# A change to a kernel

A Trainium2 kernel in raw Bass. Each change is traced through the code before it is run; then its result is given, and at the end why.

## The inputs

From the reference program:

~~~python
D_MODEL = 1024
BATCH = 1
SEQ = 512
DEPTH = 2
DEC_BATCH = 8
DEC_SEQ = 16
PAST_LEN = 256
CHUNK = 64
N_HEADS = 8
N_KV_HEADS = 2
HEAD_DIM = 64
GQA_GROUP = N_HEADS // N_KV_HEADS
ATT_WIDTH = N_HEADS * HEAD_DIM
KV_WIDTH = N_KV_HEADS * HEAD_DIM
IDX_HEADS = 8
IDX_DIM = 32
TOPK_MAX = 256
Q_BLOCK = 128
SGU_GROUPS = 4
SGU_CHUNK = 128
SGU_WIDTH = 512
SGU_GDIM = SGU_WIDTH // SGU_GROUPS
N_GROUPS = 4
EXP_PER_GROUP = 8
EXP_TOPK = 2
EXP_HIDDEN = 128
ROPE_THETA = 10000.0
EPS = 1e-6
IN_SPLITS = (ATT_WIDTH, KV_WIDTH, KV_WIDTH, IDX_HEADS * IDX_DIM, IDX_DIM, IDX_HEADS, SGU_WIDTH, SGU_WIDTH, D_MODEL, D_MODEL)
IN_OFFSETS = tuple(int(o) for o in np.cumsum(IN_SPLITS)[:-1])
IN_COLS = int(sum(IN_SPLITS))
kernel_name = 'hybrid_dsa_sgu_hmoe_stream_step'
_drawn_inputs = setup_inputs
def setup_inputs(seed: int = 0) -> dict:
    key = jax.random.key(seed)
    ks = jax.random.split(key, 23)
    def nrm(k, shape, scale):
        return scale * jax.random.normal(k, shape, jnp.float32)
    L, D = DEPTH, D_MODEL
    return {
        'x_prompt': nrm(ks[0], (BATCH, SEQ, D), 1.0),
        'x_sample': nrm(ks[1], (DEC_BATCH, DEC_SEQ, D), 1.0),
        'cache_k': nrm(ks[2], (L, DEC_BATCH, PAST_LEN, N_KV_HEADS, HEAD_DIM), 1.0),
        'cache_v': nrm(ks[3], (L, DEC_BATCH, PAST_LEN, N_KV_HEADS, HEAD_DIM), 1.0),
        'cache_kidx': nrm(ks[4], (L, DEC_BATCH, PAST_LEN, IDX_DIM), 1.0),
        'norm1': 1.0 + nrm(ks[5], (L, D), 0.02),
        'w_in': nrm(ks[6], (L, D, IN_COLS), D ** -0.5),
        'sgu_ln_g': 1.0 + nrm(ks[7], (L, SGU_WIDTH), 0.02),
        'sgu_ln_b': nrm(ks[8], (L, SGU_WIDTH), 0.02),
        'sgu_w': nrm(ks[9], (L, SGU_GROUPS, SGU_CHUNK, SGU_CHUNK), SGU_CHUNK ** -0.5),
        'sgu_b': 1.0 + nrm(ks[10], (L, SGU_GROUPS, SGU_CHUNK), 0.1),
        'w_pa': nrm(ks[11], (L, ATT_WIDTH, D), ATT_WIDTH ** -0.5),
        'w_pb': nrm(ks[12], (L, SGU_WIDTH, D), SGU_WIDTH ** -0.5),
        'w_out': nrm(ks[13], (L, D, D), D ** -0.5),
        'norm2': 1.0 + nrm(ks[14], (L, D), 0.02),
        'w_rg': nrm(ks[15], (L, D, N_GROUPS), D ** -0.5),
        'b_rg': nrm(ks[16], (L, N_GROUPS), 0.01),
        'w_re': nrm(ks[17], (L, D, N_GROUPS * EXP_PER_GROUP), D ** -0.5),
        'b_re': nrm(ks[18], (L, N_GROUPS * EXP_PER_GROUP), 0.01),
        'w_eg': nrm(ks[19], (L, N_GROUPS, EXP_PER_GROUP, D, EXP_HIDDEN), D ** -0.5),
        'w_eu': nrm(ks[20], (L, N_GROUPS, EXP_PER_GROUP, D, EXP_HIDDEN), D ** -0.5),
        'w_ed': nrm(ks[21], (L, N_GROUPS, EXP_PER_GROUP, EXP_HIDDEN, D), EXP_HIDDEN ** -0.5),
        'final_norm': 1.0 + nrm(ks[22], (D,), 0.02),
    }
def setup_inputs(seed=0):
    import zlib
    import numpy as np
    out = dict(_drawn_inputs(seed))
    spreads = {}
    factors = {'sgu_ln_b': 2.982, 'b_rg': 2.946, 'final_norm': 2.816}
    for name, (base, spread) in spreads.items():
        noise = np.random.default_rng([zlib.crc32(name.encode()), seed]).standard_normal(out[name].shape)
        drawn = base * np.exp(spread * noise) if base else spread * noise
        out[name] = jnp.asarray(drawn.astype(out[name].dtype))
    for name, factor in factors.items():
        out[name] = (out[name] * factor).astype(out[name].dtype)
    return out
~~~

## The kernel

This version passes the check below. Parts that the changes do not touch are left out, as marked.

~~~python
from contextlib import ExitStack
import numpy as np
import concourse.bass as bass
from concourse import mybir
F32, I32, U32 = mybir.dt.float32, mybir.dt.int32, mybir.dt.uint32
ALU = mybir.AluOpType
ACT = mybir.ActivationFunctionType
AX = mybir.AxisListType
P = 128
DEPTH, D = 2, 1024
SEQ, STREAMS, FRAMES, PAST = 512, 8, 16, 256
PT = SEQ // P
NT = PT + 1
ROWS = NT * P
KD = D // P
HEADS, KV, HD = 8, 2, 64
GQ = HEADS // KV
IH, ID = 8, 32
# ... lines 19 to 21 left out
EPS = 1e-6
ATT_SCALE = HD ** -0.5
# ... lines 24 to 29 stand in the diff
TOPK_P, TOPK_S = 128, 68
KEYS = [P * (t + 1) for t in range(PT)] + [PAST + FRAMES]
MB_AT = [sum(KEYS[:t]) for t in range(NT)]
MB_W = sum(KEYS)
NEG = -3.3e38
SEL = -3.4e38
OFF = -1e30
# ... lines 37 to 49 left out
NOWHERE = 1e6
(QU, KU, IU, UU, VU, KCU, VCU, SU) = range(8)
# ... lines 52 to 58 stand in the diff
PBUF = 4
SBANK = (0, 1, 6)
PROMPT_UNITS = [(t, j, g) for t in range(PT) for j in range(GQ) for g in range(KV)]
STREAM_UNITS = [(PT, j, g) for g in range(KV) for j in range(GQ)]
ATT_UNITS = PROMPT_UNITS + STREAM_UNITS
NPU, NAU = len(PROMPT_UNITS), len(ATT_UNITS)
# ... lines 65 to 71 stand in the diff
    ctx = ExitStack()
    with ctx:
        def sb(name, shape):
            return ctx.enter_context(nc.sbuf_tensor(name, shape, F32))
        def sem(name):
            return ctx.enter_context(nc.semaphore(name))
# ... lines 78 to 80 left out
        qkv = sb("qkv", [P, NT, QKV_W])
# ... lines 82 to 88 left out
        ident = sb("ident", [P, P])
        tril = sb("tril", [P, P])
        rope_t = sb("rope_t", [P, NT, HD + ID])
        quad = sb("quad", [P, 2, P])
        pair = sb("pair", [P, 4, P])
        own = sb("own", [P, STREAMS])
        gain = sb("gain", [P, DEPTH, 2, KD])
# ... lines 96 to 109 stand in the diff
        over_new = stat[0:1, 59:60]
        qit = att[:, :, :].rearrange("p a b -> p (a b)")[:, 0:1024].rearrange("p (j r) -> p j r", j=2)
        kit = att[:, :, :].rearrange("p a b -> p (a b)")[:, 1024:1536]
        kis = att[:, :, :].rearrange("p a b -> p (a b)")[:, 1536:1536 + 2 * KEYS[PT]].rearrange(
# ... lines 114 to 117 left out
        qts = sgt_flat[:, 0:2048].rearrange("p (s j q) -> p s j q", s=4, j=GQ)
# ... lines 119 to 121 left out
        ks_rep = [sgt_flat[:, 2048:2176], sgt_flat[:, 2176:2304]]
        def score(t):
            return mb[:, MB_AT[t]:MB_AT[t] + KEYS[t]]
        probs = [scr[:, 512 * i:512 * i + 512] for i in range(PBUF)]
        probs_t = [ring[:, VCU % SLOTS, 2048 + 512 * i:2560 + 512 * i] for i in range(2)]
        relu_b = [scr[:, 0:512], scr[:, 512:1024]]
# ... lines 128 to 161 left out
        before = scr[:, 1728:1856]
        (chosen, total, base, rank, number) = (
            scr[:, P + 160 * i:P + 160 * (i + 1)].rearrange("p (t e) -> p t e", t=NT) for i in range(5))
# ... lines 165 to 172 left out
        yout = [scr[0:BR, D * z:D * (z + 1)] for z in range(YBUF)]
        xn2 = [uv[:, :, :, :].rearrange("p c t w -> p (c t w)")[:, D * t:D * (t + 1)] for t in range(NT)]
# ... lines 175 to 180 stand in the diff
        s_gain = sem("s_gain")
        s_out = sem("s_out")
        s_fin = sem("s_fin")
        s_squares = sem("s_squares")
        s_roots = sem("s_roots")
        s_fin_x = sem("s_fin_x")
        s_go = {e: sem(f"s_go_{e}") for e in ("pe", "act", "dve", "pool")}
        params, ln_loaded, wr_loaded = sem("params"), sem("ln_loaded"), sem("wr_loaded")
        kv_out, sguv_out = sem("kv_out"), sem("sguv_out")
        x_in = [sem(f"x_in{q}") for q in range(SLOTS)]
        y_out = [sem(f"y_out{z}") for z in range(YBUF)]
        x_over, y_over = sem("x_over"), sem("y_over")
# ... lines 193 to 199 stand in the diff
                 "sw_psum sw_done sg_psum sg_used sgt_psum sgt_done mg_gate mg_proj mg_sig mg_done "
# ... lines 201 to 207 stand in the diff
         sw_psum, sw_done, sg_psum, sg_used, sgt_psum, sgt_done, mg_gate, mg_proj, mg_sig, mg_done,
         mt_psum, mt_done, xo_psum, xo_done, r_psum, r_exp, r_sub, gu_psum, silu_done, h_done,
         xd_out, chosen_ready, count_psum, experts_known, onehot_ready, table_psum, table_ready,
         xin_psum, xin_ready, turn, over_free, over_sent, over_w, y_ready, y_psum, dve_chain, act_chain) = made = [sem(n) for n in names]
        combine_in = [sem(f"combine_in{t}") for t in range(NT)]
# ... lines 213 to 219 left out
        def earlier(eng):
            return eng.value_load(over_past[:, 0:1], min_val=0, max_val=16 * OVER * DEPTH)
        def next_layer(eng, key):
# ... lines 223 to 228 stand in the diff
                sp.dma_start(x[:, t, :], a["x_prompt"][0, t * P:(t + 1) * P, :]).then_inc(s_x[t], 16)
            sp.dma_start(x[:, PT, :], a["x_sample"].rearrange("b t d -> (b t) d")).then_inc(s_x[PT], 16)
            with sp.Fori(0, DEPTH) as L:
                w_in = a["w_in"][L].rearrange("(p k) c -> p k c", k=KD)
                def load(u, dst, src):
                    sp.dma_start(dst, src).then_inc(slot[u % SLOTS], 16)
                def at(u):
# ... lines 236 to 238 left out
                for u in range(16):
                    if u >= SLOTS:
                        sp.wait_ge(unit_done, u - SLOTS + 1)
# ... lines 242 to 252 left out
                    elif u == KCU:
                        for h in range(2):
                            for g in range(KV):
                                c0 = 512 * (2 * h + g)
# ... lines 257 to 269 left out
                    elif u in PABU:
                        c0 = BLK * PABU.index(u)
# ... lines 272 to 277 left out
                    else:
                        c0 = BLK * OUTU.index(u)
# ... lines 280 to 288 left out
                for q in range(SLOTS):
                    sp.wait_ge(unit_done, 13 + q)
                    expert(q, EXPERTS * L + q, slot[q])
                for t in range(NT):
                    sp.wait_ge(xn_ready, NT + t + 1)
# ... lines 294 to 299 left out
                with sp.If(sp.value_load(over_count[:, 0:1], min_val=0, max_val=OVER) != 0):
# ... lines 301 to 305 left out
                    sp.sem_inc(over_sent, 1)
                sp.wait_ge(y_psum, EXPERTS)
                for z in range(YBUF):
                    sp.wait_ge(y_out[z], 16 * (EXPERTS // YBUF) * L + (16 * (EXPERTS // YBUF) + 16))
                    sp.sem_inc(turn, 1)
                sp.wait_ge(turn, YBUF)
# ... lines 312 to 314 left out
                sp.sem_clear(range(layer_sems[0].num, layer_sems[-1].num + 1))
                for key in s_go:
                    sp.sem_inc(s_go[key], 1)
# ... lines 318 to 321 left out
            sp.dma_start(o[1].rearrange("b t d -> (b t) d"), x[:, PT, :]).then_inc(s_out, 16)
            sp.wait_ge(s_out, 16 * NT)
        @block.gpsimd
        def _(pool):
# ... lines 326 to 345 stand in the diff
                               base=0, pattern=[[-FRAMES, STREAMS]], channel_multiplier=1).then_inc(s_pool, 1)
            pool.wait_ge(s_pool, 2)
            pool.affine_select(out=own[:, :], in_=own[:, :], compare_op=ALU.is_ge, fill=0.0,
                               base=FRAMES - 1, pattern=[[FRAMES, STREAMS]], channel_multiplier=-1).then_inc(s_pool, 1)
            pool.wait_ge(s_pool, 3)
            for b in range(STREAMS):
                q = slice(FRAMES * b, FRAMES * (b + 1))
                pool.memset(quad[32 * (b % 4):32 * (b % 4) + 32, b // 4, q], 1.0).then_inc(s_pool, 1)
                pool.wait_ge(s_pool, 4 + 2 * b)
# ... lines 355 to 368 stand in the diff
                pool.dma_start(sbias[:, 0, :], a["sgu_b"][L].rearrange("g i -> i g")).then_inc(params, 16)
                for b in range(STREAMS):
                    q = slice(FRAMES * b, FRAMES * (b + 1))
                    pool.dma_start(sbias[q, 1, :], a["sgu_b"][L][:, 0:FRAMES].rearrange("g i -> i g")).then_inc(params, 16)
                    pool.dma_start(corner[q, :, :], a["sgu_w"][L][:, 0:FRAMES, 0:FRAMES].rearrange("g i j -> i g j")).then_inc(params, 16)
                for t in range(NT):
                    pool.wait_ge(rope_done, t + 1)
                    for c0, w, n in ((K0, P, 0), (V0, P, 1), (KI0, ID, 2)):
                        if t < PT:
                            dst = o[2 + n][L][0, t * P:(t + 1) * P]
                            dst = dst if n == 2 else dst.rearrange("t g d -> t (g d)")
                        else:
                            dst = o[5 + n][L]
                            dst = dst.rearrange("b t d -> (b t) d") if n == 2 else dst.rearrange("b t g d -> (b t) (g d)")
                        pool.dma_start(dst, qkv[:, t, c0:c0 + w]).then_inc(kv_out, 16)
                    dst = ki_rep[:, t * P:(t + 1) * P] if t < PT else kis_rep
                    if t == PT:
                        pool.tensor_copy(qis_rep[:, :, :, :],
                                         qkv[:, t, QI0:KI0].rearrange("p (h d) -> p h d", h=IH).unsqueeze(2).broadcast_to([P, IH, 4, ID]))
                    pool.tensor_copy(dst.rearrange("p (c d) -> p c d", c=4),
                                     over(qkv[:, t, KI0:KI0 + ID], 4, 1, [P, 4, ID])).then_inc(rep_done, 1)
# ... lines 390 to 408 stand in the diff
                pool.wait_ge(s_psum, NAU)
# ... lines 410 to 417 left out
                def gather(b, q, landed_sem):
                    pool.tensor_copy(now[0][q], table[:, 0, bass.ds(b, 1)]).then_inc(s_pool, 1)
                    pool.wait_ge(s_pool, 1)
                    pool.sem_clear(s_pool)
# ... lines 422 to 424 left out
                def scatter(b, q, z, sent_sem):
                    pool.tensor_copy(now[1][q], table[:, 1, bass.ds(b, 1)]).then_inc(s_pool, 1)
                    pool.wait_ge(s_pool, 1)
                    pool.sem_clear(s_pool)
# ... lines 429 to 456 left out
                power(rs, ss, 1.0 / D, sq_done, 2 * NT, rs_ready)
                next_layer(pool, "pool")
# ... lines 459 to 465 stand in the diff
                    pe.wait_ge(xn_ready, NT * phase + t + 1)
# ... lines 467 to 474 left out
            with pe.Fori(0, DEPTH) as L:
# ... lines 476 to 479 left out
                def project(u, t, out, w=BLK):
                    rhs = unit(u)[:, 0:KD * w].rearrange("p (k c) -> p k c", k=KD)
                    for k in range(KD):
                        mm = pe.matmul(out, xt[:, k, t * P:(t + 1) * P], rhs[:, k, :],
                                       start=(k == 0), stop=(k == KD - 1))
                    return mm
                jobs = [(u, t) for u in (QU, KU, IU, UU, VU) for t in range(NT)]
                def proj_job(n):
# ... lines 488 to 497 left out
                    if t == NT - 1 and u != IU:
                        pe.drain().then_inc(unit_done, 1)
# ... lines 500 to 509 left out
                pe.drain().then_inc(unit_done, 1)
# ... lines 511 to 513 left out
                pe.wait_ge(rep_done, NT)
# ... lines 515 to 533 left out
                for at, t in enumerate(IDX_TILES):
                    for h in range(IH):
                        m = IH * at + h
                        if m >= 4:
                            pe.wait_ge(idx_relu, m - 3)
# ... lines 539 to 549 left out
                pe.wait_ge(idx_relu, IH * len(IDX_TILES))
# ... lines 551 to 554 left out
                for j in range(GQ):
                    for t in range(PT):
                        mm = pe.transpose(banks[4 + j][:, t * P:(t + 1) * P], qkv[:, t, j * P:(j + 1) * P], idm)
                    mm.then_inc(qk_psum, 1)
                pe.wait_ge(qk_done, 1 + GQ)
# ... lines 560 to 567 stand in the diff
                        kc = unit(KCU)[:, 0:2048].rearrange("p (h g s c) -> p h g s c", h=2, g=KV, s=4)
                        for s in range(2):
                            for h in range(2):
# ... lines 571 to 581 stand in the diff
                    if g:
                        pe.drain().then_inc(unit_done, 1)
                    pe.wait_ge(qts_done, g + 1)
                def logits(n):
# ... lines 586 to 590 left out
                    out = banks[SBANK[n % len(SBANK)]][:, 0:KEYS[t]]
                    if t < PT:
                        r = slice(HD * g, HD * g + HD)
# ... lines 594 to 600 stand in the diff
                    pe.wait_ge(p_ready, n + 1)
                    if n >= 2:
                        pe.wait_ge(pt_done, n - 1)
                    blocks = range(t + 1) if t < PT else (0, 1, 3)
                    for i, c in enumerate(blocks):
# ... lines 606 to 608 left out
                def values(n):
# ... lines 610 to 621 left out
                    else:
# ... lines 623 to 626 left out
                        for b in range(STREAMS):
                            for h in range(2):
                                q0 = FRAMES * b
                                mm = pe.matmul(o_b[r, j * P + q0:j * P + q0 + FRAMES], vc[:, b, h, r],
                                               pt[:, h * P + q0:h * P + q0 + FRAMES], start=False,
                                               stop=(b == STREAMS - 1 and h == 1))
                    mm.then_inc(pv_done, 1)
                    if n == NAU - 1 or ATT_UNITS[n + 1][0] != t:
                        pe.drain().then_inc(o_psum, 1)
# ... lines 636 to 648 stand in the diff
                        values(n - 1)
                values(NAU - 1)
                pe.drain().then_inc(unit_done, 1)
                for m in range(2):
                    pe.wait_ge(swm_ready, m + 1)
                    if m == 0:
                        src = unit(SU)[:, 0:512]
                    else:
                        src = unit(SU)[:, 1024:1536]
# ... lines 658 to 660 left out
                pe.drain().then_inc(unit_done, 1)
# ... lines 662 to 679 left out
                for n in range(2 * NT):
                    c, t = divmod(n, NT)
                    b = banks[4 * (n % 2):4 * (n % 2) + 4]
                    if n >= 2:
                        pe.wait_ge(mg_done, n - 1)
# ... lines 685 to 692 stand in the diff
                    for half_, src in ((0, att), (1, sgt)):
                        for j in range(4):
                            mm = pe.matmul(b[2 + half_][:, :], src[:, j, t * P:(t + 1) * P], w[:, 4 * half_ + j, :],
# ... lines 696 to 702 stand in the diff
                    if n >= 4:
# ... lines 704 to 707 left out
                for n in range(2 * NT):
# ... lines 709 to 715 left out
                    project(OUTU[c], t, banks[4 + n % 4][:, :]).then_inc(xo_psum, 1)
                    if t == NT - 1:
                        pe.drain().then_inc(unit_done, 1)
# ... lines 719 to 743 left out
                pe.drain().then_inc(xin_psum, 1)
# ... lines 745 to 806 left out
        def _(act):
            def squares(t, junk, done):
                act.activation(junk, x[:, t, :], ACT.Square, accum_out=ss[:, t:t + 1]).then_inc(done, 1)
# ... lines 810 to 812 left out
            with act.Fori(0, DEPTH) as L:
# ... lines 814 to 830 left out
                act.activation(kis[:, :, 0:PAST], banks[0][:, :].rearrange("p (s k) -> p s k", s=2), ACT.Copy).then_inc(kx_done, 1)
                for n in range(3 * NT, 4 * NT):
                    proj_out(n)
                for i, dst in enumerate((kit, qit[:, 0, :], qit[:, 1, :])):
                    act.wait_ge(kx_psum, i + 2)
                    act.activation(dst, banks[1 + i][:, :], ACT.Copy).then_inc(kx_done, 1)
                act.wait_ge(kx_psum, 5)
                for c in range(4):
                    r = slice(ID * c, ID * c + ID)
                    src = banks[0][r, 0:P].rearrange("p (s q) -> p s q", s=2)[:, :, FRAMES * c:FRAMES * c + FRAMES]
                    ins = act.activation(kis[r, :, PAST:PAST + FRAMES], src, ACT.Copy)
                ins.then_inc(kx_done, 1)
                for at, t in enumerate(IDX_TILES):
                    for h in range(IH):
                        m = IH * at + h
                        act.wait_ge(idx_psum, m + 1)
                        if m >= 2:
                            act.wait_ge(idx_used, m - 1)
                        act.activation(relu_b[m % 2][:, 0:KEYS[t]], banks[m % 4][:, 0:KEYS[t]], ACT.Relu).then_inc(idx_relu, 1)
                    for n in V_JOBS.get(at, ()):
                        proj_out(n)
                for i, dst in enumerate([kt[:, :]] + [qt[:, j, :] for j in range(GQ)]):
# ... lines 853 to 867 stand in the diff
                    act.wait_ge(p_raw, n + 1)
                    act.activation(probs[k][:, 0:KEYS[t]], probs[k][:, 0:KEYS[t]], ACT.Exp,
                                   bias=nmx[:, k:k + 1], scale=ATT_SCALE, accum_out=den[:, k:k + 1]).then_inc(p_exp, 1)
                def probs_out(n):
# ... lines 872 to 876 left out
                    act.activation(probs_t[n % 2][:, 0:w], banks[2 + n % 2][:, 0:w], ACT.Copy).then_inc(pt_done, 1)
                def tile_out(t):
                    act.wait_ge(o_psum, t + 1)
                    act.activation(att[:, :, t * P:(t + 1) * P],
# ... lines 881 to 888 stand in the diff
                        probs_out(n - 1)
# ... lines 890 to 893 left out
                for m in range(2):
                    act.wait_ge(sw_psum, m + 1)
                    act.activation(scr[:, 512 * m:512 * m + 512], banks[6 + m][:, :], ACT.Copy).then_inc(sw_done, 1)
                for t in range(NT):
                    act.wait_ge(sgt_psum, t + 1)
                    act.activation(sgt[:, :, t * P:(t + 1) * P],
                                   banks[4 + t % 4][:, :].rearrange("p (g q) -> p g q", g=SG), ACT.Copy).then_inc(sgt_done, 1)
                for n in range(2 * NT):
# ... lines 902 to 904 left out
                    for m in range(2):
                        c0 = 1024 * (n % 2) + 512 * m
                        ins = act.activation(scr[:, c0:c0 + 512], banks[4 * (n % 2) + m][:, :], ACT.Sigmoid)
                    ins.then_inc(mg_sig, 1)
                for n in range(2 * NT):
                    t, hf = divmod(n, 2)
                    act.wait_ge(mt_psum, n + 1)
                    act.activation(xt[:, 4 * hf:4 * hf + 4, t * P:(t + 1) * P],
                                   banks[n % 4][:, :].rearrange("p (k q) -> p k q", k=4), ACT.Copy).then_inc(mt_done, 1)
# ... lines 914 to 921 left out
                act.drain().then_inc(y_ready, 2)
# ... lines 923 to 940 left out
                with act.If(act.value_load(over_count[:, 0:1], min_val=0, max_val=OVER) != 0):
                    sent = earlier(act)
                    with act.Fori(0, OVER) as v:
                        silu(v + EXPERTS, 0)
                        act.wait_ge(y_out[0], 16 * (EXPERTS // YBUF) * L + (16 * (EXPERTS // YBUF) + 16))
                        act.sem_inc(over_free, 1)
                        act.wait_ge(y_over, sent + (16 * v + 16))
                        results(v + EXPERTS, 0)
                for t in range(NT):
                    act.wait_ge(x_new, t + 1)
# ... lines 951 to 953 left out
        def _(dve):
            V = nc.vector
            count = [0]
            def then(ins):
                count[0] += 1
                ins.then_inc(dve_chain, 1)
                dve.wait_ge(dve_chain, count[0])
            def rows(phase, t):
                if phase == 0 and t >= 2:
                    dve.wait_ge(xt_psum, 2 * (t - 1))
                V.tensor_scalar(xn2[t] if phase else xn[t % 2], x[:, t, :], rs[:, t:t + 1], None, ALU.mult).then_inc(xn_ready, 1)
# ... lines 965 to 972 left out
            def rotate(t, c0, heads, d, table):
                h2 = d // 2
                src = qkv[:, t, c0:c0 + heads * d].rearrange("p (h a i) -> p h a i", a=2, i=h2)
# ... lines 976 to 980 left out
                for z in range(2):
                    V.tensor_tensor(t1[:, :, z, :], src[:, :, z, :], over(cos, heads, 1, bc), ALU.mult)
                    ins = V.tensor_tensor(t2[:, :, z, :], src[:, :, 1 - z, :], over(sin, heads, 1, bc), ALU.mult)
# ... lines 984 to 998 stand in the diff
                then(V.tensor_tensor(e8, e8, w16e[:, :, 0:NE], ALU.mult))
                then(V.tensor_reduce(esum, e8, AX.X, ALU.add))
# ... lines 1001 to 1008 left out
            def dispatch(L):
# ... lines 1010 to 1035 left out
                src, dst, step = need, scan_a, 1
                while step < EXPERTS:
                    V.tensor_copy(dst[:, 0:step], src[:, 0:step])
                    then(V.tensor_tensor(dst[:, step:], src[:, step:], src[:, :EXPERTS - step], ALU.add))
                    src, dst, step = dst, (scan_b if dst is scan_a else scan_a), 2 * step
# ... lines 1041 to 1074 left out
                V.nop().then_inc(table_ready, 1)
                gates()
# ... lines 1077 to 1083 stand in the diff
                count[0] = 0
                rows(0, 0)
                rows(0, 1)
                for t in range(NT):
                    rows_transposed(0, t, L)
# ... lines 1089 to 1094 stand in the diff
                    k_all = HEADS + KV
                    rotate(t, 0, k_all, HD, rope_t[:, t, 0:HD])
                    rotate(t, QI0, IH + 1, ID, rope_t[:, t, HD:HD + ID])
                    V.tensor_scalar(qkv[:, t, WI0:QKV_W], qkv[:, t, WI0:QKV_W], IH ** -0.5, None,
                                    ALU.mult).then_inc(rope_done, 1)
                for j in range(2):
                    dve.wait_ge(kx_psum, 6 + j)
                    for s in range(2):
                        ins = V.tensor_tensor(qis[:, s, 4 * j:4 * j + 4, :],
                                              banks[1 + j][:, :].rearrange("p (h q) -> p h q", h=4),
                                              over(quad[:, s, :], 4, 1, [P, 4, P]), ALU.mult)
                    ins.then_inc(qis_done, 1)
                V.memset(score(0)[:, :], 0.0).then_inc(dve_chain, 1)
                count[0] += 1
# ... lines 1109 to 1130 stand in the diff
                        if i == 0:
                            dve.wait_ge(proj_free, 5 * NT)
# ... lines 1133 to 1148 left out
                    else:
                        V.tensor_tensor(v, v, ln_b, ALU.add).then_inc(ln_done, 1)
                def masked_logits(n):
# ... lines 1152 to 1158 stand in the diff
                        ins.then_inc(qts_done, 1)
                    k = n % PBUF
# ... lines 1161 to 1163 left out
                    then(V.tensor_tensor_reduce(out=probs[k][:, 0:KEYS[t]], in0=banks[SBANK[n % len(SBANK)]][:, 0:KEYS[t]], in1=score(t),
                                                scale=1.0, scalar=NEG, op0=ALU.add, op1=ALU.max,
# ... lines 1166 to 1211 left out
                for n in range(2 * NT):
# ... lines 1213 to 1220 left out
                    if n == 2 * NT - 1:
                        dve.wait_ge(rows_sent, 1)
                    V.tensor_tensor(uv[:, c, t, :], t1, t2, ALU.add).then_inc(mg_done, 1)
# ... lines 1224 to 1347 left out
~~~

## The check

Each version is built for the chip and then run in the instruction-level simulator with its race detector on. The run must end, and the outputs must be finite and agree with the reference within bounds. A version can fail by a data race, a semaphore race, a deadlock, NaN or inf, wrong values, a read of memory that it has not written, or a refusal by the build. The simulator fills memory that was never written with NaN and refuses most reads of bytes that still belong to an earlier tile.

## Change 1, to the kernel above

~~~diff
--- before.py
+++ after.py
@@ -24,6 +24,7 @@
 COLS = 4136
 K0, V0, QI0, KI0, WI0 = 512, 640, 768, 1024, 1056
 QKV_W = 1064
+SK0 = (0, QI0)
 Q_REP = 272
 U0, VS0, GA0, GB0 = 1064, 1576, 2088, 3112
 BLK = 512
@@ -52,7 +53,7 @@
 GAU, GBU, PABU = (8, 11), (9, 12), (10, 13)
 OUTU = (14, 15)
 IDX_TILES = (3, 2, 1, 4)
-V_JOBS = {0: range(4 * NT, 4 * NT + 3), 1: range(4 * NT + 3, 5 * NT)}
+V_JOBS = {1: range(4 * NT, 4 * NT + 3), 3: range(4 * NT + 3, 5 * NT)}
 UNIT_DMAS = {u: 1 for u in range(16)} | {IU: 3, KCU: 4, VCU: 2, PABU[0]: 4, PABU[1]: 4}
 def landed(u):
     return 16 * sum(UNIT_DMAS[v] for v in range(u + 1) if v % SLOTS == u % SLOTS)
@@ -65,7 +66,7 @@
 LN_FROM = 2 * NT + 2
 LOOK = 3
 QUERIES_AT = {NPU: 0, NPU + GQ: 1}
-KEYS_AT = {NPU - 10: ((0, 0),), NPU - 8: ((0, 1),), NPU - 6: ((0, 2),), NPU + 1: ((1, 0), (1, 1), (1, 2))}
+KEYS_AT = {NPU - 24 + 3 * i: divmod(i, 3) for i in range(6)}
 def over(ap, n, axis, shape):
     return ap.unsqueeze(axis).broadcast_to(shape)
 def build(nc, a, o):
@@ -96,14 +97,14 @@
         rbias = sb("rbias", [P, NG + EXPERTS])
         sbias = sb("sbias", [P, 2, SG])
         corner = sb("corner", [P, SG, FRAMES])
-        stat = sb("stat", [P, 76])
+        stat = sb("stat", [P, 92])
         ss, rs = stat[:, 0:5], stat[:, 5:10]
         mx, nmx, den, rden = (stat[:, 60 + PBUF * i:60 + PBUF * (i + 1)] for i in range(4))
         moments = stat[:, 18:28].rearrange("p (t c) -> p t c", c=2)
         lrs = stat[:, 28:33]
         half = stat[:, 33:38]
         bns = stat[:, 38:44]
-        best = stat[:, 44:52]
+        bests = [stat[:, c:c + 8] for c in (44, 76, 84)]
         var_e = stat[:, 52:57]
         over_sum = stat[0:1, 57:58]
         over_past = stat[0:1, 58:59].bitcast(I32)
@@ -175,6 +176,7 @@
         xin = [xn2[q][0:BR, :] for q in range(SLOTS)]
         banks = [ctx.enter_context(nc.psum_tensor(f"bank{i}", [P, BLK], F32)) for i in range(8)]
         s_const = sem("s_const")
+        s_ident = sem("s_ident")
         s_pool = sem("s_pool")
         s_rope = sem("s_rope")
         s_x = [sem(f"s_x{t}") for t in range(NT)]
@@ -193,7 +195,7 @@
         first = sem("arrived")
         arrived = first
         slot = [sem(f"slot{i}") for i in range(SLOTS)]
-        names = ("unit_done rows_sent sq_done x_new rs_ready xn_ready "
+        names = ("weighted ks_rep_done score_done unit_done rows_sent sq_done x_new rs_ready xn_ready "
                  "xt_psum xt_done proj_psum proj_free rope_done rep_done kx_psum kx_done qis_done idx_psum "
                  "idx_relu idx_used qk_psum qk_done s_psum p_raw p_exp p_ready pt_psum pt_done "
                  "pv_done o_psum o_done ks_psum ks_done qts_done ln_stat ln_rs ln_done swm_ready "
@@ -201,7 +203,7 @@
                  "mt_psum mt_done xo_psum xo_done r_psum r_exp r_sub gu_psum silu_done h_done "
                  "xd_out chosen_ready count_psum experts_known onehot_ready table_psum table_ready "
                  "xin_psum xin_ready turn over_free over_sent over_w y_ready y_psum dve_chain act_chain").split()
-        (unit_done, rows_sent, sq_done, x_new, rs_ready, xn_ready,
+        (weighted, ks_rep_done, score_done, unit_done, rows_sent, sq_done, x_new, rs_ready, xn_ready,
          xt_psum, xt_done, proj_psum, proj_free, rope_done, rep_done, kx_psum, kx_done, qis_done, idx_psum,
          idx_relu, idx_used, qk_psum, qk_done, s_psum, p_raw, p_exp, p_ready, pt_psum, pt_done,
          pv_done, o_psum, o_done, ks_psum, ks_done, qts_done, ln_stat, ln_rs, ln_done, swm_ready,
@@ -223,6 +225,24 @@
             eng.drain().then_inc(arrived, 1)
             eng.wait_ge(s_go[key], 1)
             eng.sem_clear(s_go[key])
+        def key_scores(eng, at):
+            t = IDX_TILES[at]
+            s = score(t)
+            for h in range(IH):
+                m = IH * at + h
+                eng.wait_ge(idx_relu, m + 1)
+                w = qkv[:, t, WI0 + h:WI0 + h + 1]
+                r = relu_b[m % 2][:, 0:KEYS[t]]
+                if h == 0:
+                    ins = eng.tensor_scalar(s, r, w, None, ALU.mult)
+                elif eng is nc.vector:
+                    ins = eng.scalar_tensor_tensor(s, r, w, s, ALU.mult, ALU.add)
+                else:
+                    eng.tensor_scalar(r, r, w, None, ALU.mult).then_inc(weighted, 1)
+                    eng.wait_ge(weighted, (IH - 1) * (at - 1) + h)
+                    ins = eng.tensor_tensor(s, s, r, ALU.add)
+                ins.then_inc(idx_used, 1)
+                eng.wait_ge(idx_used, m + 1)
         @block.sync
         def _(sp):
             for t in range(PT):
@@ -326,20 +346,29 @@
             for l in range(DEPTH):
                 pool.dma_start(gain[:, l, 0, :], a["norm1"][l].rearrange("(p k) -> p k", k=KD)).then_inc(s_gain, 16)
                 pool.dma_start(gain[:, l, 1, :], a["norm2"][l].rearrange("(p k) -> p k", k=KD)).then_inc(s_gain, 16)
+            def power(dst, src, scale, ready, n, out_sem, w=NT):
+                pool.wait_ge(ready, n)
+                pool.tensor_scalar(dst, src, scale, EPS, ALU.mult, ALU.add).then_inc(s_pool, 1)
+                pool.wait_ge(s_pool, 1)
+                pool.sem_clear(s_pool)
+                pool.tensor_tensor(dst, dst, half[:, 0:w], ALU.pow).then_inc(out_sem, 1)
+            pool.memset(ident[:, :], 0.0)
+            pool.memset(half, -0.5).then_inc(s_pool, 1)
+            pool.wait_ge(s_pool, 1)
+            pool.sem_clear(s_pool)
+            pool.affine_select(out=ident[:, :], in_=ident[:, :], compare_op=ALU.not_equal, fill=1.0,
+                               base=0, pattern=[[-1, P]], channel_multiplier=1).then_inc(s_ident, 1)
+            power(rs, ss, 1.0 / D, s_squares, NT, s_roots)
             pool.dma_start(rope_t[:, :, :], a["rope"].rearrange("t p c -> p t c")).then_inc(s_rope, 16)
             for q, done in enumerate((*y_out, y_over)):
                 pool.dma_start(yd[q * P:(q + 1) * P, 0:HD + ID], a["rope"][q]).then_inc(done, 16)
-            pool.memset(ident[:, :], 0.0)
             pool.memset(tril[:, :], 1.0)
             pool.memset(quad[:, :, :], 0.0)
             pool.memset(pair[:, :, :], 0.0)
             pool.memset(own[:, :], 1.0)
-            pool.memset(half, -0.5)
             pool.memset(over_sum, 0.0)
             pool.memset(mb[:, 0:P], 0.0).then_inc(s_pool, 1)
             pool.wait_ge(s_pool, 1)
-            pool.affine_select(out=ident[:, :], in_=ident[:, :], compare_op=ALU.not_equal, fill=1.0,
-                               base=0, pattern=[[-1, P]], channel_multiplier=1)
             pool.affine_select(out=tril[:, :], in_=tril[:, :], compare_op=ALU.is_ge, fill=0.0,
                                base=0, pattern=[[-1, P]], channel_multiplier=1)
             pool.affine_select(out=own[:, :], in_=own[:, :], compare_op=ALU.is_ge, fill=0.0,
@@ -355,14 +384,7 @@
                 pool.memset(pair[64 * (b % 2):64 * (b % 2) + 64, b // 2, q], 1.0).then_inc(s_pool, 1)
                 pool.wait_ge(s_pool, 5 + 2 * b)
             pool.sem_inc(s_const, 1)
-            def power(dst, src, scale, ready, n, out_sem, w=NT):
-                pool.wait_ge(ready, n)
-                pool.tensor_scalar(dst, src, scale, EPS, ALU.mult, ALU.add).then_inc(s_pool, 1)
-                pool.wait_ge(s_pool, 1)
-                pool.sem_clear(s_pool)
-                pool.tensor_tensor(dst, dst, half[:, 0:w], ALU.pow).then_inc(out_sem, 1)
             pool.sem_clear(s_pool)
-            power(rs, ss, 1.0 / D, s_squares, NT, s_roots)
             with pool.Fori(0, DEPTH) as L:
                 pool.dma_start(rbias[:, 0:NG], a["b_rg"][L].partition_broadcast(P)).then_inc(params, 16)
                 pool.dma_start(rbias[:, NG:], a["b_re"][L].partition_broadcast(P)).then_inc(params, 16)
@@ -390,19 +412,23 @@
                 pool.wait_ge(unit_done, SU - SLOTS + 1)
                 pool.dma_start(ln_g, a["sgu_ln_g"][L].partition_broadcast(P)).then_inc(ln_loaded, 16)
                 pool.dma_start(ln_b, a["sgu_ln_b"][L].partition_broadcast(P)).then_inc(ln_loaded, 16)
+                for at in range(1, len(IDX_TILES)):
+                    key_scores(pool, at)
+                    pool.sem_inc(score_done, 1)
                 pool.wait_ge(qk_psum, 1 + GQ)
+                for g in range(KV):
+                    c0 = K0 + HD * g
+                    pool.tensor_copy(ks_rep[g].rearrange("p (c d) -> p c d", c=2),
+                                     over(qkv[:, PT, c0:c0 + HD], 2, 1, [P, 2, HD])).then_inc(ks_rep_done, 1)
                 for g in range(KV):
                     if g:
                         power(lrs, moments[:, :, 1], 1.0, ln_stat, 1, ln_rs)
                         pool.wait_ge(ln_done, NT)
                         pool.dma_start(o[8][L].rearrange("b t c -> (b t) c"), uv[:, 1, PT, :]).then_inc(sguv_out, 16)
-                        pool.wait_ge(ks_psum, 4)
+                        pool.wait_ge(ks_psum, 7)
                     q = qkv[:, PT, 0:512].rearrange("p (j g d) -> p j g d", g=KV, j=GQ)[:, :, g, :]
-                    c0 = K0 + HD * g
                     pool.tensor_copy(qkv[:, 0:GQ, Q_REP:Q_REP + P].rearrange("p j (c d) -> p j c d", c=2),
-                                     q.unsqueeze(2).broadcast_to([P, GQ, 2, HD]))
-                    pool.tensor_copy(ks_rep[g].rearrange("p (c d) -> p c d", c=2),
-                                     over(qkv[:, PT, c0:c0 + HD], 2, 1, [P, 2, HD])).then_inc(rep_done, 1)
+                                     q.unsqueeze(2).broadcast_to([P, GQ, 2, HD])).then_inc(rep_done, 1)
                 pool.wait_ge(kv_out, 48 * NT * L + 48 * NT)
                 pool.wait_ge(sguv_out, 16 * L + 16)
                 pool.sem_inc(rows_sent, 1)
@@ -459,7 +485,7 @@
             pool.dma_start(fin_gain, a["final_norm"].partition_broadcast(P)).then_inc(s_rope, 16)
         @block.tensor
         def _(pe):
-            pe.wait_ge(s_const, 1)
+            pe.wait_ge(s_ident, 1)
             idm = ident[:, :]
             def norm_transposes(phase, tiles):
                 for t in tiles:
@@ -560,8 +586,6 @@
                 def stream_keys(g, step):
                     if g == 0 and step == 0:
                         wait_unit(KCU)
-                    if g and step == 0:
-                        pe.wait_ge(qts_done, g)
                     if g or step:
                         pe.wait_ge(ks_done, 3 * g + step)
                     if step < 2:
@@ -571,11 +595,14 @@
                                 mm = pe.transpose(banks[7][:, 256 * s + 128 * h:256 * s + 128 * h + 128],
                                                   kc[:, h, g, 2 * step + s, :], idm)
                     else:
-                        pe.wait_ge(rep_done, NT + 1 + g)
+                        pe.wait_ge(ks_rep_done, g + 1)
                         mm = pe.transpose(banks[7][:, 0:P], ks_rep[g], idm)
                     mm.then_inc(ks_psum, 1)
                 def stream_queries(g):
-                    pe.wait_ge(ks_done, 3 * g + 3)
+                    pe.wait_ge(ks_done, 6)
+                    pe.wait_ge(rep_done, NT + 1 + g)
+                    if g:
+                        pe.wait_ge(qts_done, g)
                     for j in range(GQ):
                         mm = pe.transpose(banks[7][:, j * P:(j + 1) * P], qkv[:, j, Q_REP:Q_REP + P], idm)
                     mm.then_inc(ks_psum, 1)
@@ -594,7 +621,8 @@
                         mm = pe.matmul(out, qt[r, j, t * P:(t + 1) * P], kt[r, 0:KEYS[t]], start=True, stop=True)
                     else:
                         for s in range(4):
-                            mm = pe.matmul(out, qts[:, s, j, :], qkv[:, s, 0:KEYS[t]], start=(s == 0), stop=(s == 3))
+                            mm = pe.matmul(out, qts[:, s, j, :], qkv[:, s, SK0[g]:SK0[g] + KEYS[t]],
+                                           start=(s == 0), stop=(s == 3))
                     mm.then_inc(s_psum, 1)
                 def probs_transposes(n):
                     t, j, g = ATT_UNITS[n]
@@ -636,13 +664,9 @@
                 for n in range(LOOK):
                     logits(n)
                 for n in range(NAU):
-                    if n < NPU:
-                        for step in KEYS_AT.get(n, ()):
-                            stream_keys(*step)
+                    if n in KEYS_AT:
+                        stream_keys(*KEYS_AT[n])
                     probs_transposes(n)
-                    if n >= NPU:
-                        for step in KEYS_AT.get(n, ()):
-                            stream_keys(*step)
                     if n + LOOK < NAU:
                         logits(n + LOOK)
                     if n >= 1:
@@ -685,8 +709,12 @@
                     if t == 0:
                         wait_unit(GAU[c])
                         wait_unit(GBU[c])
-                    project(GAU[c], t, b[0][:, :])
+                    mm = project(GAU[c], t, b[0][:, :])
+                    if t == NT - 1:
+                        mm.then_inc(unit_done, 1)
                     project(GBU[c], t, b[1][:, :]).then_inc(mg_gate, 1)
+                    if t == NT - 1:
+                        pe.drain().then_inc(unit_done, 1)
                     if t == 0:
                         wait_unit(PABU[c])
                     w = unit(PABU[c]).rearrange("p (n c) -> p n c", n=8)
@@ -696,7 +724,7 @@
                                            start=(j == 0), stop=(j == 3))
                     mm.then_inc(mg_proj, 1)
                     if t == NT - 1:
-                        pe.drain().then_inc(unit_done, 3)
+                        pe.drain().then_inc(unit_done, 1)
                 pe.wait_ge(mg_done, 2 * NT)
                 for n in range(2 * NT):
                     t, hf = divmod(n, 2)
@@ -853,15 +881,16 @@
                     act.wait_ge(qk_psum, i + 1)
                     act.activation(dst, banks[0 if i == 0 else 3 + i][:, :], ACT.Copy).then_inc(qk_done, 1)
                 def stream_keys(g, step):
-                    act.wait_ge(ks_psum, 4 * g + step + 1)
+                    act.wait_ge(ks_psum, 3 * g + step + 1)
+                    act.wait_ge(kv_out, 48 * NT * L + 48 * NT)
                     if step < 2:
-                        ins = act.activation(qkv[:, 2 * step:2 * step + 2, 0:PAST],
+                        ins = act.activation(qkv[:, 2 * step:2 * step + 2, SK0[g]:SK0[g] + PAST],
                                              banks[7][:, :].rearrange("p (s k) -> p s k", s=2), ACT.Copy)
                     else:
                         for c in range(2):
                             r = slice(HD * c, HD * c + HD)
                             src = banks[7][r, 0:P].rearrange("p (s q) -> p s q", s=4)[:, :, FRAMES * c:FRAMES * c + FRAMES]
-                            ins = act.activation(qkv[r, 0:4, PAST:PAST + FRAMES], src, ACT.Copy)
+                            ins = act.activation(qkv[r, 0:4, SK0[g] + PAST:SK0[g] + PAST + FRAMES], src, ACT.Copy)
                     ins.then_inc(ks_done, 1)
                 def exps(n):
                     t, k = ATT_UNITS[n][0], n % PBUF
@@ -881,8 +910,8 @@
                                    banks[4 + t % 2][:, :].rearrange("p (j q) -> p j q", j=GQ), ACT.Copy).then_inc(o_done, 1)
                 exps(0)
                 for n in range(NAU):
-                    for step in KEYS_AT.get(n, ()):
-                        stream_keys(*step)
+                    if n in KEYS_AT:
+                        stream_keys(*KEYS_AT[n])
                     if n + 1 < NAU:
                         exps(n + 1)
                     if n >= 1:
@@ -984,15 +1013,26 @@
                 then(ins)
                 V.tensor_tensor(src[:, :, 0, :], t1[:, :, 0, :], t2[:, :, 0, :], ALU.subtract)
                 then(V.tensor_tensor(src[:, :, 1, :], t1[:, :, 1, :], t2[:, :, 1, :], ALU.add))
-            def select(t):
-                s = score(t)
-                k = TOPK_P if t < PT else TOPK_S
-                for r in range(-(-k // 8)):
-                    then(V.max(best, s))
-                    if k - 8 * r < 8:
-                        then(V.memset(best[:, k - 8 * r:8], SEL))
-                    then(V.match_replace(out=s, in_to_replace=best, in_values=s, imm_value=SEL))
-                then(V.tensor_scalar(s, s, SEL, OFF, ALU.not_equal, ALU.mult))
+            def select(tiles):
+                last = {t: count[0] for t in tiles}
+                def step(t, make, *args, **kwargs):
+                    dve.wait_ge(dve_chain, last[t])
+                    make(*args, **kwargs).then_inc(dve_chain, 1)
+                    count[0] += 1
+                    last[t] = count[0]
+                for r in range(TOPK_P // 8):
+                    turn = [(t, score(t), bests[i], TOPK_P if t < PT else TOPK_S) for i, t in enumerate(tiles)]
+                    turn = [u for u in turn if 8 * r < u[3]]
+                    for t, s, best, k in turn:
+                        step(t, V.max, best, s)
+                    for t, s, best, k in turn:
+                        if k - 8 * r < 8:
+                            step(t, V.memset, best[:, k - 8 * r:8], SEL)
+                    for t, s, best, k in turn:
+                        step(t, V.match_replace, out=s, in_to_replace=best, in_values=s, imm_value=SEL)
+                for t in tiles:
+                    step(t, V.tensor_scalar, score(t), score(t), SEL, OFF, ALU.not_equal, ALU.mult)
+                dve.wait_ge(dve_chain, count[0])
             def gates():
                 dve.wait_ge(r_exp, 2)
                 then(V.tensor_reduce(gsum, eg, AX.X, ALU.add))
@@ -1077,7 +1117,6 @@
                 each = [P, 2, NT, EXPERTS]
                 then(V.tensor_tensor(part, mine, gate.unsqueeze(1).broadcast_to(each), ALU.mult))
                 then(V.tensor_reduce(pair_at[:, 2, :, :], part, AX.X, ALU.add))
-            dve.wait_ge(s_const, 1)
             dve.wait_ge(s_gain, 32 * DEPTH)
             dve.wait_ge(s_roots, 1)
             with dve.Fori(0, DEPTH) as L:
@@ -1089,6 +1128,7 @@
                     if t + 2 < NT:
                         rows(0, t + 2)
                 dve.wait_ge(s_rope, 16)
+                dve.wait_ge(s_const, 1)
                 for t in range(NT):
                     dve.wait_ge(proj_free, 2 * NT + t + 1)
                     dve.wait_ge(xt_psum, 2 * NT)
@@ -1109,22 +1149,15 @@
                 dve.wait_ge(dve_chain, count[0])
                 then(V.memset(score(0)[0:64, 64:P], OFF))
                 dve.wait_ge(rope_done, NT)
-                for at, t in enumerate(IDX_TILES):
-                    s = score(t)
-                    for h in range(IH):
-                        m = IH * at + h
-                        dve.wait_ge(idx_relu, m + 1)
-                        w = qkv[:, t, WI0 + h:WI0 + h + 1]
-                        r = relu_b[m % 2][:, 0:KEYS[t]]
-                        if h == 0:
-                            ins = V.tensor_scalar(s, r, w, None, ALU.mult)
-                        else:
-                            ins = V.scalar_tensor_tensor(s, r, w, s, ALU.mult, ALU.add)
-                        ins.then_inc(idx_used, 1)
-                        dve.wait_ge(idx_used, m + 1)
+                key_scores(nc.vector, 0)
+                then(V.memset(score(IDX_TILES[0])[0:64, KEYS[IDX_TILES[0]] - 64:], NEG))
+                select(IDX_TILES[:1])
+                dve.wait_ge(score_done, len(IDX_TILES) - 1)
+                for t in IDX_TILES[1:]:
                     if t < PT:
-                        then(V.memset(s[0:64, KEYS[t] - 64:KEYS[t]], NEG))
-                    select(t)
+                        ins = V.memset(score(t)[0:64, KEYS[t] - 64:], NEG)
+                then(ins)
+                select(IDX_TILES[1:])
                 def ln_step(i):
                     if i < 2 * NT:
                         t, what = divmod(i, 2)
@@ -1152,7 +1185,7 @@
                     t = ATT_UNITS[n][0]
                     if n in QUERIES_AT:
                         g = QUERIES_AT[n]
-                        dve.wait_ge(ks_psum, 4 * g + 4)
+                        dve.wait_ge(ks_psum, 7 + g)
                         for s in range(4):
                             ins = V.tensor_tensor(qts[:, s, :, :], banks[7][:, :].rearrange("p (j q) -> p j q", j=GQ),
                                                   over(pair[:, s, :], GQ, 1, [P, GQ, P]), ALU.mult)
~~~

### Trace

1. The diff, hunk by hunk.
- `SK0 = (0, QI0)`: a second column base, 768, in `qkv`.
- `V_JOBS`: V projections move from `at` 0 and 1 to 1 and 3.
- `KEYS_AT`: six key steps at units 8, 11, ... 23, one each.
- `stat` grows from 76 to 92 columns; `best` becomes `bests`.
- `s_ident`, `weighted`, `ks_rep_done`, `score_done` are new semaphores.
- `key_scores(eng, at)`: the index score loop, on Vector or Pool, over `relu_b`, `mb`, `idx_relu`, `idx_used`.
- Pool prologue: `power` and `ident` move ahead of the other constants.
- Pool layer body: scores for `at` 1 to 3; both `ks_rep` copies first; `ks_psum` wait 4 becomes 7.
- PE: waits `s_ident`; stream keys and queries on bank 7 get new counts; logits read `SK0[g]`; `unit_done` is split 1+1+1.
- ACT: `stream_keys` gets new counts and a `kv_out` wait.
- Vector: `select(tiles)` interleaves three tiles; `s_const` is waited later; the score loop shrinks to `at` 0.
- Vector queries wait `ks_psum` 7+g.

2. `qkv` columns. Group 0 keys fill 0:272 in tiles 0 to 3 and `Q_REP` fills 272:400. Group 1 keys fill 768:1040. K (512:640), V (640:768) and the weights (1056:1064) stay clear. Columns 1024:1040 are index keys, which output DMAs read. `act.wait_ge(kv_out, 48 * NT * L + 48 * NT)` covers all 3·NT DMAs of the layer at 16 each, so they have landed. The `qit` copies that ACT makes before this follow PE's transposes, and `ki_rep` copies precede `rep_done` NT. Closed.

3. Bank 7. Key step i on PE waits `ks_done` 3g+step = i; ACT waits `ks_psum` i+1. Six steps give `ks_psum` 6 and `ks_done` 6. `stream_queries(0)` waits `ks_done` 6 and `rep_done` NT+1, and gives 7. Vector waits 7, then increments `qts_done`. Pool waits 7 before it overwrites `Q_REP` for g=1; `stream_queries(1)` waits `rep_done` NT+2 and `qts_done` 1, and gives 8, which Vector waits as 7+1. SBANK is 0, 1, 6, probability transposes use 2 and 3, and output tiles 4 and 5. Closed.

4. Keys at unit 8: NPU = 4·4·2 = 32, so 32-24 = 8, and the last is 23. PE waits `ks_rep_done` g+1. Pool makes those copies after `qk_psum` 5, before it waits on anything in attention. No cycle appears.

5. Prologue. `ident` is memset, then `half` with an increment, then `wait_ge(s_pool, 1)`, then the select increments `s_ident`. Both memsets are per-core on the core's own partitions, and the select works on those partitions too. `power` waits `s_squares`, which ACT raises from `x` alone as printed. `s_pool` is cleared before its next use, which starts again at 1. Vector waits `s_const` before the rope and `quad` uses. Closed on printed lines; lines 810 to 812 of ACT are left out.

6. `select`. `last[t]` makes each step of a tile wait for that tile's previous step on the in-order `dve_chain`. With k=68: r=8 gives 68-64=4, so `best[:, 4:8]` is set to SEL; r=9 drops the tile. The three `bests` are 44:52, 76:84 and 84:92, disjoint from 60:76. The final wait takes everything. Tile 3 alone uses `bests[0]` first and ends fully waited. Closed.

7. `weighted`: at=1, h=1 waits 1; at=2, h=1 waits 8 after 7 from at=1; at=3, h=7 waits 21. The Pool is the only incrementer. Its in-place multiply of `r` is followed by the add, which increments `idx_used`; ACT rewrites the buffer only after that count. `score_done` reaches 3, as Vector waits. Closed.

8. `idx_used` now has two incrementing engines. Vector gives m=0..7 and Pool m=8..31. Does anything order Vector's increment for m=7 before Pool's for m=8? ACT at m=8 runs `act.wait_ge(idx_used, m - 1)`, which is 7: that covers Vector's m=0..6 only. ACT then writes `relu_b[0]` and raises `idx_relu` to 9. Pool at m=8 waits `idx_relu` 9 and nothing else, runs `tensor_scalar(s, r, w)` and increments `idx_used`. Vector's m=7 started on `idx_relu` 8 and `idx_used` 7, and may still run.

9. Could an earlier Pool wait order it? Before `key_scores` Pool waits `unit_done` SU-SLOTS+1. The waits `13 + q` over 16 units make SLOTS 4, so the value is 4, which counts the first four units. The printed drain before `pe.wait_ge(rep_done, NT)` precedes all index matmuls, so that does not cover Vector's m=7. PE's own `idx_relu` m-3 wait concerns ACT only. Nothing closes the gap.

10. Consequences. With seven increments in, the eighth can come from Vector m=7 or Pool m=8. Two waits ask for 8:
- ACT at m=9: `wait_ge(idx_used, 8)`, then a Relu into `relu_b[1]`, which Vector m=7 reads.
- Vector at m=7: `wait_ge(idx_used, 8)`, then `memset(score(3)[0:64, 448:])`, over the bytes that m=7 is writing.
If Pool's increment comes first, both pass early. The Trainium skill's architecture page says engines run in parallel and synchronise only by semaphores, so only such a wait could order the two increments. In plain timing Vector m=7 (512 columns) would likely finish before ACT m=8 plus Pool m=8 (384 columns), so the values may come out right; the ordering is still missing.

11. Later trips: at m=16 and m=24 both sides of the boundary are Pool, which waits its own count m+1 each trip. At m=8 Pool waits 9, which needs all eight of Vector's. The gap is only at the handover.

12. Remaining: `unit_done` increments for GAU, GBU and PABU come from PE in order: the first on the last matmul of `project`, the others on drains. The sum of 3 is kept. `V_JOBS` order matches on ACT; PE lines 539 to 549 are left out.

13. Weighing: the layout, counts and banks close. The one open fault is `idx_used` 8, which either engine's unordered increment can meet. It exists on every run as an ordering fault. The `relu_b[1]` and `score(3)` data races follow only through that wait, so the semaphore race is met first. The forecast is a refusal by the race detector for a semaphore race.

Verdict before the run: it fails with a semaphore race (chance of passing: 10 in 100).

### Result

The version failed with a semaphore race.

~~~text
SemaphoreRace: DVE (I-3877) waits for semaphore $157 idx_used >= 8, which can be met by DVE (I-3875) (incremented it to 8) and also by Pool (I-568) (incremented it to 9): on hardware the wait may pass after either.
~~~

## Trying a fix

Steps 8 to 10 found this fault: DVE's `idx_used >= 8` can count Pool's m=8 increment in place of DVE's m=7 one. Pool must wait for 8 before its first increment. Waiting once before its loop also protects ACT's m=9 wait.

~~~diff
--- before.py
+++ after.py
@@ -413,4 +413,5 @@
                 pool.dma_start(ln_g, a["sgu_ln_g"][L].partition_broadcast(P)).then_inc(ln_loaded, 16)
                 pool.dma_start(ln_b, a["sgu_ln_b"][L].partition_broadcast(P)).then_inc(ln_loaded, 16)
+                pool.wait_ge(idx_used, IH)
                 for at in range(1, len(IDX_TILES)):
                     key_scores(pool, at)
~~~

Pool's increments now all follow DVE's eight, so neither wait for 8 can count one of them early. DVE's m=7 needs only `idx_relu` 8, and ACT's m=7 needs `idx_used` 6, so the new wait closes no cycle. Later counts come from Pool alone. The remaining risk is a fault this one hid, in left-out aliases of `mb` or `scr`, in bank sharing after the `V_JOBS` move, or in the stream keys; the printed counts for these close. Chance of passing: 77 in 100.

The patched version passed the check.

The pass confirms that the one wait, `pool.wait_ge(idx_used, IH)`, cures the reported race; the patched version was not run on a chip. The same wait protects ACT's m = 9 wait by the code's order. The message of the failed run did not name that wait; the pass covers it in the simulator. The patch gives up one overlap: Pool's m = 8 multiply can no longer run beside Vector's m = 7. No other printed place needs the same repair.

## Why change 1 failed

A wait may not be satisfiable by an increment that is ordered neither after the wait nor after the increments that the wait counts; the result message applies this rule. Before the change Vector alone incremented `idx_used` and waited on its own count each trip.

A chip could be harmed: the Trainium skill's architecture page calls unsynchronised concurrent access a real hazard. Here ACT could overwrite `relu_b[1]` while Vector's m = 7 still reads it, likely rarely. Both writes to `score(3)` are Vector's, and its queue is strict FIFO, so harm there is less certain.

The trace in hindsight. The forecast before the first run was right. Step 8 decided it, with the missing order between the two engines, and step 10 named the value 8 and the Vector wait that the message reports. ACT's wait at m = 9 for the same value is not in the message; its exposure follows from the code.

Steps 7, 8 and 10 hold on a recount: Pool's `weighted` waits run from 1 to 21, and ACT waits for 7 at m = 8 and for 8 at m = 9. The key steps of step 4 fall at units 8 to 23.

Step 5 leaned on left-out ACT lines and step 12 on left-out PE lines, as each said; step 9 inferred SLOTS as 4 from printed waits. The pass of the patched version, which keeps the layout, key steps, `select` and prologue, supports those closures in the simulator only.

To carry over. When a loop that counts on one semaphore is split between two engines, check at the handover each wait that the first engine's increments are meant to meet: the second engine's first increment must be ordered after that wait, or after the increments that the wait counts.
